# A change to a kernel

A Trainium2 kernel in Tile. Each change is traced through the code before it is run; then its result is given, and at the end why.

## The inputs

From the reference program:

~~~python
D_MODEL = 1024
BATCH = 1
SEQ = 512
DEPTH = 1
N_HEADS = 8
N_KV_HEADS = 2
HEAD_DIM = 64
GQA_GROUP = N_HEADS // N_KV_HEADS
ATTN_DIM = N_HEADS * HEAD_DIM
KV_DIM = N_KV_HEADS * HEAD_DIM
WINDOW = 128
ATTN_BLOCK = 128
ROT_DIM = HEAD_DIM // 4
ROPE_THETA = 500000.0
CONV_DIM = D_MODEL // 2
CONV_WIDTH = 3
SPLIT_SIZES = (ATTN_DIM, KV_DIM, KV_DIM, CONV_DIM, CONV_DIM, CONV_DIM, D_MODEL, D_MODEL)
PROJ_WIDTH = sum(SPLIT_SIZES)
SPLIT_POINTS = tuple(int(v) for v in np.cumsum(SPLIT_SIZES)[:-1])
N_GROUPS = 4
EXPERTS_PER_GROUP = 8
N_EXPERTS = N_GROUPS * EXPERTS_PER_GROUP
TOP_K = 2
D_FF_EXPERT = D_MODEL // 4
MOE_BLOCK = 128
NORM_EPS = 1e-6
MASK_VALUE = -1e30
DEPTH_2 = 2
GRID_W = 64
Q_BLOCK = 128
ROPE_THETA_2 = 10000.0
EPS = 1e-6
A_HEADS = 8
A_KV_HEADS = 2
B_HEADS = 8
B_Q_RANK = 384
B_KV_RANK = 256
B_NOPE = 64
B_ROPE = 32
B_V = 64
C_HEADS = 16
C_WIN_ROWS = 8
C_WIN_COLS = 16
D_FF = 4 * D_MODEL
A_Q = A_HEADS * HEAD_DIM
A_KV = A_KV_HEADS * HEAD_DIM
def setup_inputs(seed=0):
    out = dict(first_inputs(seed))
    for name, value in second_inputs(seed + 1).items():
        if name != "x":
            out[name + "_2"] = value
    return out
def setup_inputs(seed=0):
    import zlib
    import numpy as np
    out = dict(_drawn_inputs(seed))
    spreads = {}
    factors = {'q_norm_g': 7.567,
     'k_norm_g': 8.0,
     'attn_sink': 8.0,
     'b_router_group': 7.907,
     'b_router_expert': 5.142,
     'norm_mix_2': 4.155,
     'ev_a_q_norm_2': 8.0,
     'ev_a_k_norm_2': 8.0,
     'ev_b_q_norm_2': 8.0,
     'ev_b_kv_norm_2': 8.0,
     'od_rpb_2': 7.115}
    for name, (base, spread) in spreads.items():
        noise = np.random.default_rng([zlib.crc32(name.encode()), seed]).standard_normal(out[name].shape)
        drawn = base * np.exp(spread * noise) if base else spread * noise
        out[name] = __import__('jax').numpy.asarray(drawn.astype(out[name].dtype))
    for name, factor in factors.items():
        out[name] = (out[name] * factor).astype(out[name].dtype)
    return out
~~~

## The kernel

This version passes the check below. Parts that the changes do not touch are left out, as marked.

~~~python
from contextlib import ExitStack
import numpy as np
import concourse.bass as bass
import concourse.tile as tile
from concourse import mybir
F32 = mybir.dt.float32
F32R = mybir.dt.float32r
BF = mybir.dt.bfloat16
I32 = mybir.dt.int32
AF = mybir.ActivationFunctionType
OP = mybir.AluOpType
AX = mybir.AxisListType
T = 512
D = 1024
NB = 8
# ... lines 16 to 20 left out
class Core:
    def __init__(self, ctx, tc, aps):
# ... lines 23 to 25 left out
        self.slab = ctx.enter_context(tc.tile_pool(name="slab", bufs=1))
        self.wp = ctx.enter_context(tc.tile_pool(name="wp", bufs=1))
        self.tmp = ctx.enter_context(tc.tile_pool(name="tmp", bufs=1))
        self.ps = ctx.enter_context(tc.tile_pool(name="ps", bufs=1, space=bass.MemoryType.PSUM))
# ... lines 30 to 40 left out
        self.side = []
        self.due = []
        self.ratio = 1.0
        self.raw = {}
        self.spl = {}
    def add_job(self, ap, blocks, split=True, ring=0):
        j = len(self.jobs)
        self.jobs.append((ap, ring))
        gs, off = [], 0
        for w, n in blocks:
            if not split:
                gs.append((off, w * n, w))
                off += w * n
                continue
            while n:
                k = min(n, SPL // w)
                gs.append((off, w * k, w))
                off += w * k
                n -= k
        gs = [(j, o, n, w, split, i == len(gs) - 1) for i, (o, n, w) in enumerate(gs)]
        return gs
    def _dma(self, most=None):
        while self.n_dma < (most or len(self.jobs)):
# ... lines 64 to 78 left out
    def _split(self, upto):
        nc = self.nc
        while self.n_split < len(self.groups) and self.n_split <= upto:
            j, off, n, w, split, last = self.groups[self.n_split]
            if not split or j not in self.raw:
# ... lines 84 to 91 left out
            if last:
                self._free(j)
    def blk_w(self, ahead=NSPL - 1):
        g = self.cur
        j, off, n, w, split, last = self.groups[g]
# ... lines 97 to 112 left out
    def slab_ring(self):
        def take():
            tag = "HL"[self.turns % 2]
            self.turns += 1
            return self.slab.tile([128, 4096], F32, name="es" + tag, tag=tag)
        self.rings[2] = [take, 2, 0]
        self._dma()
    def mark(self, label):
        pass
    def pool(self, es, name, side="left"):
        return es.enter_context(self.tc.tile_pool(name=name, bufs=1, side=side, reuse_waits="tile"))
    def bank(self, tag="acc"):
        bufs = {"acc": 2, "S": 3, "T": 2, "O": 1}[tag]
        return self.ps.tile([128, 512], F32, name="ps" + tag, tag=tag, bufs=bufs)
    def t512(self, dt=F32, tag="t", bufs=7, pool=None):
        return (pool or self.tmp).tile([128, 512], dt, name=tag, tag=tag, bufs=bufs)
    def run(self, main):
        n = 0.0
        for _ in main:
            self.tick()
            n += self.ratio
            while n >= 1:
                n -= 1
                self.step()
        self.mark("rest")
        while self.side or self.due:
            self.tick()
            self.step()
    def later(self, n, f):
        self.due.append([n, f])
    def tick(self):
        self.now += 1
        for e in list(self.due):
            e[0] -= 1
            if e[0] <= 0:
                self.due.remove(e)
                e[1]()
    def step(self):
        if self.side:
            try:
                next(self.side[0])
            except StopIteration:
                self.side.pop(0)
    def mm3(self, acc, wh, wl, xh, xl, first, last):
        nc = self.nc
        nc.tensor.matmul(acc, wh, xh, start=first, stop=False)
        nc.tensor.matmul(acc, wh, xl, start=False, stop=False)
        nc.tensor.matmul(acc, wl, xh, start=False, stop=last)
    def block(self, nk, xh, xl, acc, first=True, last=True, x0=0):
        for k in range(nk):
            wh, wl = self.blk_w()
            self.mm3(acc[:wh.shape[1]], wh, wl, xh[:, x0 + k], xl[:, x0 + k],
                     first and k == 0, last and k == nk - 1)
            yield
    def split(self, src, h, l, scale=None):
        nc = self.nc
        if scale is None:
            nc.scalar.copy(h, src)
            nc.vector.tensor_sub(l, src, h)
        else:
            nc.scalar.activation(h, src, AF.Copy, scale=scale)
            nc.vector.scalar_tensor_tensor(l, src, scale, h, op0=OP.mult, op1=OP.subtract)
# ... lines 175 to 210 left out
    def norm_begin(self, g0):
        H = self.slab.tile([128, NB, T], F32R, name="xh", tag="H")
        L = self.slab.tile([128, NB, T], F32R, name="xl", tag="L")
        s = self.tmp.tile([128, T], F32, name="ss", tag="ss", bufs=1)
        def done(d, xd):
            self.split(xd, H[:, d], L[:, d], self.gains[:, g0 + d:g0 + d + 1])
            self.square(s, xd, d)
        return H, L, s, done
    def square(self, s, x, d):
        if d == 0:
            self.nc.scalar.activation(s, x, AF.Square)
        else:
            q = self.t512()
            self.nc.scalar.activation(q, x, AF.Square)
            self.nc.gpsimd.tensor_add(s, s, q)
GAINS = dict(norm1=0, norm2=8, mix0=16, mix1=24, ffn0=32, ffn1=40, final=48, q=56, k=57, aq=58, ak=59,
# ... lines 227 to 240 left out
def ffn(c, X, H, L, s, finish):
    nc = c.nc
    c.mark("ffn")
    with c.tc.tile_pool(name="ffn", bufs=1, reuse_waits="tile") as pool:
        us = {}
        st = {}
        def evac(acc, uh, ul):
            r = c.t512()
            r2 = c.t512()
            u = c.t512()
# ... lines 251 to 253 left out
            c.split(u, uh, ul)
# ... lines 255 to 261 left out
        def up(ch):
# ... lines 263 to 265 left out
            for f in range(FC):
                acc = c.bank()
                yield from c.block(8, H, L, acc)
                if ch == 0 and f == 0:
                    stats()
                    c.later(4, rows)
                    c.later(4, lambda acc=acc: evac(acc, uh[:, 0], ul[:, 0]))
                else:
                    evac(acc, uh[:, f], ul[:, f])
        def down(ch):
            uh, ul = us.pop(ch)
            for d in range(NB):
                acc = c.bank()
                yield from c.block(FC, uh, ul, acc)
# ... lines 280 to 282 left out
        def main():
            yield from up(0)
            for ch in range(8):
                if ch < 7:
                    yield from up(ch + 1)
                yield from down(ch)
        c.ratio = 1.0
        c.run(main())
def final_norm(c, X, s, out):
    nc = c.nc
    c.mark("final")
    rstd = c.row_tile(c.norm_tokens(s))
    g0 = GAINS["final"]
    for d in range(NB):
        y = c.t512()
        if d % 2 == 0:
            nc.vector.scalar_tensor_tensor(y, X[:, d], c.gains[:, g0 + d:g0 + d + 1], rstd, op0=OP.mult, op1=OP.mult)
        else:
            z = c.t512()
# ... lines 302 to 304 left out
def blocks(w, mb, kb):
    return w.reshape(kb, 128, mb, 128)
def feat(v):
    return np.ascontiguousarray(v.reshape(-1, 128).T)
def lay_ffn(up, down):
    u = blocks(up, 32, 8).transpose(2, 1, 0, 3).reshape(32, 128, 1024)
# ... lines 311 to 313 left out
    for ch in range(8):
        a = u[ch * 4:ch * 4 + 4].reshape(2, 2, 128, 1024).transpose(0, 2, 1, 3).reshape(2, 128, 2048)
        b = dn[ch * 4:ch * 4 + 4].transpose(2, 1, 0, 3).reshape(2, 4, 128, 512).transpose(0, 2, 1, 3).reshape(2, 128, 2048)
        order.append((a, b))
    jobs.append(order[0][0])
    for ch in range(8):
        if ch < 7:
            jobs.append(order[ch + 1][0])
        jobs.append(order[ch][1])
    return np.concatenate(jobs)
class Heads:
    def __init__(self, c, n, cos, sin, mask):
        self.c, self.n, self.cos, self.sin, self.mask = c, n, cos, sin, mask
        self.bank = c.bank("O")
    def take(self, acc, g, b, write):
        c, nc = self.c, self.c.nc
        z = c.t512(tag="z", bufs=4, pool=c.at)
        q = c.t512()
        nc.scalar.activation(z, acc, AF.Copy, scale=g)
# ... lines 333 to 335 left out
        def turn():
            t1 = c.t512()
            t2 = c.t512()
            nc.vector.stream_shuffle(t2, z, self.mask)
            nc.gpsimd.tensor_mul(t1, z, self.cos)
            nc.gpsimd.tensor_mul(t2, t2, self.sin)
            c.later(5, lambda: add(t1, t2))
        def add(t1, t2):
            nc.vector.tensor_add(z, t2, t1)
            write(z)
        c.later(4, sums)
        c.later(2, turn)
# ... lines 348 to 361 left out
    def scale_k(self, r, f, kst, go):
        c, nc = self.c, self.c.nc
        def rows():
# ... lines 365 to 367 left out
            c.later(2, lambda: mul(t))
        def mul(t):
            nc.vector.tensor_mul(r, r, t)
            write_k(c, r, kst)
            c.later(6, go)
        c.later(6, rows)
def v_tokens(c, acc, V, rcol):
    nc = c.nc
    vz = c.t512()
    nc.scalar.copy(vz, acc)
    def turn():
# ... lines 379 to 381 left out
        nc.vector.tensor_mul(V, t.rearrange("p (i f) -> p i f", f=128), rcol[:, :, None].to_broadcast([128, 4, 128]))
    c.later(2, turn)
# ... lines 384 to 389 left out
def write_k(c, r, kst):
# ... lines 391 to 399 left out
    c.later(4, lambda: head(1))
def pairs_attn(c, units, scores, scale, pv, sink=None, lag=2, ready=None):
    nc = c.nc
    steps = [(u, hh, i) for u in units for hh in range(2) for i in range(4)]
    st = {}
    def s_step(u, hh, i):
# ... lines 406 to 411 left out
        src, w = scores(u, hh, i, nm, p)
# ... lines 413 to 416 left out
    def t_step(u, hh, i):
        d = st[u]
        if i == 0:
            d.setdefault("pt", []).append(pv.alloc(u, hh))
        p = d["p"].pop((hh, i))
        kbs = pv.kbs(i)
# ... lines 423 to 428 left out
        if i % 2:
            nc.scalar.copy(pv.dst(d["pt"][hh], i), src)
        else:
            nc.vector.tensor_copy(pv.dst(d["pt"][hh], i), src)
    def sums(d, u):
        sm = d["sm"]
        if sink is not None:
            e = c.at.tile([128, 4, 2], F32, name="es", tag="es", bufs=2)
# ... lines 437 to 441 left out
    def f_step(u):
        d = st.pop(u)
        t = c.bank("T")
        for hh in range(2):
            c.rows(d["rs"][:, :, hh], t, 64 * hh, 64 * hh + 64)
        rb = c.t512()
        nc.scalar.copy(rb, t)
        yield
        o = c.bank("O")
        yield from pv.run(u, d["pt"], o)
        pv.busy = False
        yield
        pv.out(u, o, rb)
        yield
    c.started = n = 0
    exps, turns, ends, end = [], [], [], None
    while n < len(steps) or turns or ends or end:
        old = len(exps)
        go = did = n < len(steps) and len(turns) <= lag and (ready is None or ready(steps[n][0]))
        if go:
            exps.append(s_step(*steps[n]))
            turns.append((c.now, steps[n]))
# ... lines 464 to 466 left out
            yield
# ... lines 468 to 471 left out
        if end is not None:
            did = True
            try:
                next(end)
                yield
# ... lines 477 to 479 left out
        if ripe and not (pv.busy and turns[0][1][1] == 1):
            x = turns.pop(0)[1]
            t_step(*x)
            if x[1:] == (1, 3):
                pv.busy = True
                ends.append((c.now, x[0]))
            yield
        elif not did:
            yield
def w_jobs(c, moe):
# ... lines 490 to 492 left out
    for j in range(8):
        c.groups += c.add_job(a["w_gccp"][j], [(128, 12)])
    for j in range(4):
        c.groups += c.add_job(a["w_in_g"][j], [(128, 16)])
    for j in range(2):
        c.groups += c.add_job(a["w_ap"][j], [(128, 16)])
    next(moe)
    for j in range(4):
        c.groups += c.add_job(a["w_out"][j], [(128, 16)])
WSWAP = list(range(8, 16)) + list(range(8)) + list(range(16, 32))
class WindowPV:
    def __init__(self, c, V, vcol, oh, ol, room):
        self.c, self.V, self.vcol, self.oh, self.ol, self.room = c, V, vcol, oh, ol, room
        self.busy = False
    def kbs(self, i):
        return range(max(0, i - 1), min(3, i + 1) + 1)
    def alloc(self, u, hh):
        return self.room[(2 * u + hh) % 3]
    def dst(self, pt, i):
        k = self.kbs(i)
        return pt[:, 2 * k[0] + i + 1:2 * k[-1] + i + 2:2, :]
    def run(self, u, pt, o):
        nc = self.c.nc
        for kb in range(4):
            q = self.kbs(kb)
            for hh in range(2):
                v = self.vcol(u, hh)
                nc.tensor.matmul(o[64 * hh:64 * hh + 64, q[0] * 128:q[-1] * 128 + 128],
                                 self.V[:, kb, v:v + 64],
                                 pt[hh][:, 3 * kb + q[0] - kb + 1:3 * kb + q[-1] - kb + 2, :],
                                 start=kb == 0, stop=kb == 3, skip_group_check=True)
            yield
    def out(self, u, o, rb):
        t = self.c.t512()
        self.c.nc.vector.tensor_mul(t, o, rb)
        self.c.split(t, self.oh[:, u], self.ol[:, u])
class FullPV(WindowPV):
    def kbs(self, i):
        return range(4)
    def dst(self, pt, i):
        return pt[:, :, i * 128:i * 128 + 128]
    def run(self, u, pt, o):
        for kb in range(4):
            for hh in range(2):
                v = self.vcol(u, hh)
                self.c.nc.tensor.matmul(o[64 * hh:64 * hh + 64], self.V[:, kb, v:v + 64], pt[hh][:, kb],
                                        start=kb == 0, stop=kb == 3, skip_group_check=True)
            yield
def window(c):
    nc, a = c.nc, c.a
    G = c.gains
    c.mark("win")
    H, L, s, _ = c.norm_begin(GAINS["norm1"])
    xin = c.slab.tile([128, NB, T], F32, name="xin", tag="X")
    for d in range(NB):
# ... lines 548 to 551 left out
    for d in range(NB):
        g0 = GAINS["norm1"] + d
        c.split(xin[:, d], H[:, d], L[:, d], G[:, g0:g0 + 1])
        if d in (0, 2, 5, 7):
            c._split((0, 2, 5, 7).index(d))
        c.later(4 + 3 * d, lambda d=d: c.square(s, xin[:, d], d))
    es1, es2, es3 = ExitStack(), ExitStack(), ExitStack()
    pool2 = c.pool(es1, "win2", "right")
    qst = pool2.tile([128, 4, 2, T], F32R, name="qst")
    oh, ol = qst[:, :, 0], qst[:, :, 1]
    chl = pool2.tile([128, 8, T], F32R, name="chl", tag="sga")
    ch, cl = chl[:, :4], chl[:, 4:]
    mg = c.slab.tile([128, NB, T], F32, name="mg", tag="X")
# ... lines 565 to 573 left out
    room = [pool.tile([128, 12, 128], F32, name="pt%d" % i) for i in range(3)]
    V = pool.tile([128, 4, 128], F32, name="V")
    nsink = pool.tile([128, 8], F32, name="nsink")
    nc.vector.tensor_scalar(nsink, G[:, GAINS["sink"]:GAINS["sink"] + 8], -1.0, None, op0=OP.mult)
    st = {}
    def scores(u, hh, i, nm, sm):
# ... lines 580 to 592 left out
    def attn():
        yield from pairs_attn(c, range(4), scores, lambda u, hh, i: st["f"][:, i, 2 * u + hh:2 * u + hh + 1],
                              WindowPV(c, V, lambda u, hh: u // 2 * 64, oh, ol, room),
                              sink=lambda u: G[:, None, GAINS["sink"] + 2 * u:GAINS["sink"] + 2 * u + 2]
                              .to_broadcast([128, 4, 2]))
        es2.close()
    def evac(acc, out=None):
        z = c.t512(tag="z2", bufs=4, pool=pool2) if out is None else out
        nc.vector.tensor_mul(z, acc, st["rstd"])
        return z
    def conv(j, x, y):
        u = c.t512()
        cv = c.t512()
# ... lines 606 to 612 left out
        c.later(3, mid)
        c.later(5, sides)
        return cv
    def gate(j, cv, z):
        co = c.t512()
        nc.gpsimd.tensor_mul(co, cv, z)
        c.later(4, lambda: c.split(co, ch[:, j], cl[:, j]))
# ... lines 620 to 624 left out
    def scales():
# ... lines 626 to 630 left out
        heads.scale_k(st["k"], f[:, :, 0:2], kst, lambda: c.side.append(attn()))
    def keep_k(r):
        st["k"] = r
    def main():
        c.ratio = 0.6
        for m in range(6):
            acc = c.bank()
            yield from c.block(8, H, L, acc)
            if m == 0:
                c.later(24, stats)
                c.later(31, rows)
                heads.take(acc, G[:, GAINS["k"]:GAINS["k"] + 1], 0, keep_k)
            elif m == 5:
                v_tokens(c, acc, V, st["rcol"])
            else:
                heads.take(acc, G[:, GAINS["q"]:GAINS["q"] + 1], m, lambda r, j=m - 1: write_q(c, r, qst[:, j]))
        c.later(2, scales)
        for j in range(4):
            zs = []
            for m in range(3):
                acc = c.bank()
                yield from c.block(8, H, L, acc)
                zs.append(evac(acc))
                if m == 1:
                    cv = conv(j, zs[0], zs[1])
            gate(j, cv, zs[2])
        for d in range(NB):
            acc = c.bank()
            yield from c.block(8, H, L, acc)
            z = evac(acc)
            nc.scalar.activation(z, z, AF.Tanh, scale=0.5)
            acc = c.bank()
            yield from c.block(4, ch, cl, acc)
            nc.vector.scalar_tensor_tensor(mg[:, d], z, 1.0, acc, op0=OP.add, op1=OP.mult)
        for d in range(NB):
            acc = c.bank()
            yield from c.block(8, H, L, acc)
            if d == 0:
                st["sga"] = pool2.tile([128, 8, T], F32, name="sga", tag="sga")
            evac(acc, st["sga"][:, d])
            nc.scalar.activation(st["sga"][:, d], st["sga"][:, d], AF.Tanh, scale=0.5)
    c.run(main())
    sga = st["sga"]
# ... lines 674 to 681 stand in the diff
            yield from c.block(4, oh, ol, acc)
            t = c.t512()
            t2 = c.t512()
            nc.vector.scalar_tensor_tensor(t, sga[:, d], 1.0, acc, op0=OP.add, op1=OP.mult)
# ... lines 686 to 718 stand in the diff
        c.groups += c.add_job(a["ev_a"][j], [(128, 16)])
    c.groups += c.add_job(a["ev_b"], [(128, 16)])
    c.groups += c.add_job(a["ev_ukv"], [(128, 8), (512, 2)])
    for j in range(2):
        c.groups += c.add_job(a["ev_uq"][j], [(128, 12)])
    for j in range(4):
        c.groups += c.add_job(a["ev_out"][j], [(128, 16)])
ASWAP = list(range(16, 32)) + list(range(16))
class Cat:
    def __init__(self, *tiles):
        self.blocks = [t[:, i] for t in tiles for i in range(t.shape[1])]
    def __getitem__(self, ix):
        return self.blocks[ix[1]]
def l0(c, nn, res, norm):
    nc, a, G = c.nc, c.a, c.gains
    H, L, s = nn
    c.mark("l0")
    es = ExitStack()
    pool2 = c.pool(es, "ev2")
    qa = pool2.tile([128, 4, 2, T], F32R, name="qa")
    ob = pool2.tile([128, 4, 2, T], F32R, name="ob")
    es1 = ExitStack()
    pool = c.pool(es1, "ev")
# ... lines 742 to 744 left out
    ptx = c.slab.tile([128, 2, 4, T], F32, name="pt", tag="X")
    room = [ptx[:, 0], ptx[:, 1], pool.tile([128, 4, T], F32, name="pt2")]
# ... lines 747 to 750 left out
    st = {}
    def scores_a(u, hh, i, nm, p):
        h = 2 * u + hh
        t = c.bank("S")
        for part in range(2):
            nc.tensor.matmul(t, qa[:, u, hh, i * 128:i * 128 + 128], kA[:, u // 2, part], start=part == 0, stop=part == 1)
        nc.vector.tensor_reduce(nm, t, axis=AX.X, op=OP.max)
# ... lines 758 to 762 left out
    def scores_b(u, hh, i, nm, p):
# ... lines 764 to 770 left out
        nc.vector.tensor_reduce(nm, t, axis=AX.X, op=OP.max)
        nc.vector.tensor_scalar(nm, nm, st["nfb"][:, i:i + 1], None, op0=OP.mult)
        return t, T
    def latent(n, g0, tag, keep, after):
        ss = c.tmp.tile([128, T], F32, name="ss", tag="ss", bufs=1)
        for m in range(n):
            acc = c.bank()
            yield from c.block(8, H, L, acc)
# ... lines 779 to 792 left out
        c.later(4, scale)
    zkv = {}
    def keep_kv(m, acc, g):
        zkv[m] = c.t512(tag="z", bufs=4, pool=pool)
        nc.scalar.activation(zkv[m], acc, AF.Copy, scale=g)
    def scale_kv():
        def rows():
            t = c.bank("T")
            c.rows(st["rkv"], t)
            def mul():
                for m in range(2):
                    nc.vector.tensor_mul(zkv[m], zkv[m], t)
                c.later(3, lambda: [c.split(zkv[m], ckv[:, 0, m], ckv[:, 1, m]) for m in range(2)])
            c.later(2, mul)
        c.later(6, rows)
    def keep_q(m, acc, g):
        c.split(acc, cq[:, 0, m], cq[:, 1, m], g)
# ... lines 810 to 816 left out
    def scales():
# ... lines 818 to 822 left out
        heads.scale_k(st["k"], f[:, :, 0:2], kA, lambda: c.side.append(
            pairs_attn(c, range(4), scores_a, lambda u, hh, i: st["f"][:, i, 2 * u + hh:2 * u + hh + 1],
                       FullPV(c, VA, lambda u, hh: u // 2 * 64, qa[:, :, 0], qa[:, :, 1], room))))
    def main():
        c.ratio = 2.2
        for m in range(6):
            acc = c.bank()
            yield from c.block(8, H, L, acc)
            if m == 0:
                stats()
                c.later(4, rows)
# ... lines 834 to 836 left out
            else:
                heads.take(acc, G[:, GAINS["aq"]:GAINS["aq"] + 1], m - 1, lambda r, j=m - 2: write_q(c, r, qa[:, j]))
        c.later(5, scales)
        c.mark("l0 latent")
        yield from latent(2, GAINS["bkv"], "rkv", keep_kv, scale_kv)
        csb = pool.tile([128, 2, T], F32, name="csb", tag="cs")
        nc.gpsimd.dma_start(csb, a["evcs"][:, 2:4])
        yield from latent(3, GAINS["bq"], "rq", keep_q, lambda: None)
        c.mark("l0 kr")
        csr = csb[:, 1]
        nc.gpsimd.tensor_mul(csr, csr, st["rstd"])
        acc = c.bank()
        yield from c.block(8, H, L, acc)
        z = c.t512(tag="z", bufs=4, pool=pool)
        kb[0] = c.slab.tile([128, 4, 2, T], F32R, name="kb0", tag="H")
        kb[1] = c.slab.tile([128, 4, 2, T], F32R, name="kb1", tag="L")
        def rope_k(acc=acc, z=z):
            r, o = slice(64, 128), slice(0, 64)
            t = c.t512()
# ... lines 856 to 858 left out
            c.split(z[r], kb[0][r, 0, 0], kb[0][r, 0, 1])
            for h in range(1, 8):
                nc.gpsimd.dma_start(kb[h // 4][r, h % 4], kb[0][r, 0])
        c.later(2, rope_k)
# ... lines 863 to 866 left out
        for m in range(4):
            acc = c.bank()
            yield from c.block(2, ckv[:, 0], ckv[:, 1], acc)
            for hh in range(2):
                r = slice(64 * hh, 64 * hh + 64)
                h = 2 * m + hh
                c.split(acc[r], kb[h // 4][:64, h % 4, 0], kb[h // 4][:64, h % 4, 1])
        w = [c.blk_w(NSPL - 2), c.blk_w(NSPL - 2)]
        c.mark("l0 wait")
        while c.side:
            yield
        VB = pool.tile([128, 4, T], F32, name="VB", tag="kv")
        for i in range(4):
            acc = c.bank()
            for k in range(2):
# ... lines 882 to 886 left out
                yield
            nc.scalar.copy(VB[:, i], acc)
        pv = FullPV(c, VB, lambda u, hh: (2 * u + hh) * 64, ob[:, :, 0], ob[:, :, 1], room)
        c.side.append(pairs_attn(c, range(4), scores_b, lambda u, hh, i: st["fb"][:, i:i + 1], pv,
                                 ready=lambda u: u in qbs))
        c.mark("l0 uq")
        c.ratio = 3
        for u in range(4):
            while u >= 2 and c.started < u - 1:
                yield
            q = pool.tile([128, 2, 2, T], F32R, name="qb", tag="qb", bufs=2)
            for hh in range(2):
                acc = c.bank()
                yield from c.block(3, cq[:, 0], cq[:, 1], acc)
                z = c.t512(tag="z", bufs=4, pool=pool)
# ... lines 902 to 914 stand in the diff
    o["ev_a"] = mblocks(w[:, :1408], [4, 5, 0, 1, 2, 3, 9, 10, 6, 7], 2)
    half = lambda v: np.concatenate([v, v[..., [8, 9, 10, 11, 12, 13, 14, 15, 0, 1, 2, 3, 4, 5, 6, 7,
                                               24, 25, 26, 27, 28, 29, 30, 31, 16, 17, 18, 19, 20, 21, 22, 23]]], axis=-1)
    kr = half(w[:, 1408:]).reshape(8, 128, 2, 1, 32).repeat(2, 3).transpose(1, 0, 2, 3, 4).reshape(128, 1024)
    o["ev_b"] = np.concatenate([mblocks(w[:, :1408], [8], 1)[0], kr], axis=1)
    ukv = i["ev_b_w_ukv_2"][0].reshape(256, 8, 128)
    v = ukv[:, :, 64:].reshape(2, 128, 512).transpose(1, 0, 2).reshape(128, 1024)
    o["ev_ukv"] = np.concatenate([mblocks(ukv[:, :, :64].reshape(256, 512), [0, 1, 2, 3], 4)[0], v], axis=1)
# ... lines 923 to 929 stand in the diff
    tp = perm(t)
    row, col = tp // 64, tp % 64
    cs = np.zeros((4, 128, T), np.float32)
    parts = [rope_consts(10000.0, 32, row), rope_consts(10000.0, 32, col)]
    for x in range(2):
        cs[x] = np.tile(np.concatenate([parts[0][x], parts[1][x]]), (2, 1))
    parts = [rope_consts(10000.0, 16, row), rope_consts(10000.0, 16, col)]
    cos, sin = (np.concatenate([parts[0][x], parts[1][x]]) for x in range(2))
    cs[2] = np.concatenate([np.ones((64, T), np.float32), cos, sin])
    cs[3] = np.concatenate([cos, cos, sin, sin])
    return {"evcs": cs.transpose(1, 0, 2)}
def l1_jobs(c):
# ... lines 942 to 946 left out
    for j in range(4):
        c.groups += c.add_job(a["od_out"][j], [(128, 16)])
def l1(c, nn, res, norm):
    nc, a, G = c.nc, c.a, c.gains
    H, L, s = nn
    c.mark("l1")
    es = ExitStack()
    pool2 = c.pool(es, "od2")
    oh = pool2.tile([128, 8, T], F32R, name="oh")
    ol = pool2.tile([128, 8, T], F32R, name="ol")
    es1 = ExitStack()
    pool = c.pool(es1, "od")
    c.at, c.pbufs, c.pw = pool, 4, 384
    st = {}
    room = [pool.tile([128, 12, 128], F32, name="pt%d" % i) for i in range(3)]
    msk = pool.tile([128, 112], F32, name="msk")
    nc.scalar.dma_start(msk, a["odmask"])
    V = c.slab.tile([128, 4, D], F32, name="V", tag="X")
# ... lines 965 to 982 left out
    qk = {}
    def scores(u, hh, i, nm, sm):
        q, k = qk[u]
# ... lines 986 to 999 left out
    def main():
        load_bias(0)
        bias(0)
        for half in range(2):
            accs = [c.bank(t) for t in (("S", "S", "S", "acc"), ("acc", "T", "T", "O"))[half]]
            for k in range(8):
                wh, wl = c.blk_w()
                for i in range(4):
                    x = [y[:, k, i * 128:i * 128 + 128] for y in (H, L)]
                    nc.tensor.matmul(accs[i], x[0], wh, start=k == 0, stop=False)
                    nc.tensor.matmul(accs[i], x[0], wl, start=False, stop=False)
                    nc.tensor.matmul(accs[i], x[1], wh, start=False, stop=k == 7)
                if half == 0 and k == 2:
                    st["rcol"] = c.norm_tokens(s)
                if half == 0 and k == 5:
                    st["rstd"] = c.row_tile(st["rcol"])
            for i in range(4):
                nc.scalar.activation(V[:, i, half * 512:half * 512 + 512], accs[i], AF.Copy,
                                     scale=st["rcol"][:, i:i + 1])
        c.side.append(pairs_attn(c, range(8), scores, lambda u, hh, i: 1.0,
                                 WindowPV(c, V, lambda u, hh: (2 * u + hh) * 64, oh, ol, room),
                                 ready=lambda u: u in qk))
        c.mark("l1 pairs")
        for u in range(8):
            acc = c.bank()
            yield from c.block(8, H, L, acc)
            while c.started < u - 1:
                yield
            z = c.t512()
            nc.vector.scalar_tensor_tensor(z, acc, 0.125, st["rstd"], op0=OP.mult, op1=OP.mult)
            q = pool.tile([128, 2, T], F32R, name="q", tag="q", bufs=2)
            write_q(c, z, q)
            acc = c.bank()
            yield from c.block(8, H, L, acc)
            z = c.t512()
            nc.vector.tensor_mul(z, acc, st["rstd"])
# ... lines 1036 to 1056 stand in the diff
    return o
def l1_constants():
    qc = np.repeat(np.arange(16), 8)[:, None]
    out = []
    for i, k0, n in ((1, 0, 48), (0, 0, 32), (3, 32, 32)):
        c = 16 * i + qc
        cs = np.clip(c - 8, 0, 48)
        kc = np.arange(k0, k0 + n)[None]
        out.append(np.where((kc >= cs) & (kc < cs + 16), 0, NEG).astype(np.float32))
    return {"odmask": np.concatenate(out, axis=1)}
NE = 32
NP = 16
CAP = 64
NI = 10
def moe_jobs(c):
    gs = {}
    def piece(n, ring):
        w = c.a["e_w"][n // 3]
        o = 2 * (n % 3)
        if ring:
            gs[n] = c.add_job(w[o:o + 2].rearrange("e p n -> p e n"), [(4096, 1)], split=False, ring=ring)
        else:
            gs[n] = sum((c.add_job(w[o + e], [(2048, 1)], split=False, ring=0) for e in range(2)), [])
# ... lines 1080 to 1082 left out
    yield
# ... lines 1084 to 1090 left out
    yield
def moe_order():
    o = []
    for p in range(NP + 1):
        if p < NP:
            o += [3 * p, 3 * p + 1]
        if p:
            o.append(3 * p - 1)
    return o
class Moe:
    def __init__(self, c):
        self.es = ExitStack()
        self.c = c
        self.pool = pool = c.pool(self.es, "moe", "right")
# ... lines 1105 to 1127 left out
    def norm(self):
        c, nc = self.c, self.c.nc
        s = c.tmp.tile([128, T], F32, name="ss", tag="ss", bufs=1)
        self.lacc = c.bank("O")
        c.split(self.wr, self.wh, self.wl)
        g0 = GAINS["norm2"]
        def done(d, xd):
            h, l = c.t512(F32R), c.t512(F32R)
            c.split(xd, h, l, c.gains[:, g0 + d:g0 + d + 1])
            c.square(s, xd, d)
            def pe():
                c.mm3(self.lacc[:36], self.wh[:, d], self.wl[:, d], h, l, d == 0, d == NB - 1)
                t = c.bank("T")
                for b in range(4):
                    nc.tensor.transpose(t[:, b * 128:b * 128 + 128], xd[:, b * 128:b * 128 + 128], c.ident)
                hr = c.t512()
                nc.scalar.copy(hr, t)
                nc.scalar.dma_start(self.hrows.rearrange("(b p) d -> p b d", p=128)[:, :, d * 128:d * 128 + 128],
                                    hr.rearrange("p (b d) -> p b d", d=128))
            c.later(4, pe)
        return None, None, s, done
    def small(self, name, *shape, dt=F32):
        return self.pool.tile([128, *shape], dt, name=name)
    def first(self, name, src, mx, desc, n):
# ... lines 1152 to 1156 left out
        nc.vector.tensor_reduce(vm, v, axis=AX.X, op=OP.max)
# ... lines 1158 to 1160 left out
    def route(self, s):
        c, nc = self.c, self.c.nc
        rcol = c.norm_tokens(s)
        lg = c.t512()
# ... lines 1165 to 1174 left out
        nc.vector.tensor_reduce(gm, gl, axis=AX.X, op=OP.max)
        eg = self.small("eg", 4, 4)
        nc.vector.tensor_sub(eg, gl, gm[:, :, None].to_broadcast([128, 4, 4]))
        og = self.first("og", gl, gm, self.d4, 4)
# ... lines 1179 to 1182 left out
        nc.vector.tensor_reduce(ei, sel.rearrange("p b (g e) -> p b e g", e=8), axis=AX.X, op=OP.add)
        m1 = self.small("m1", 4)
        m2 = self.small("m2", 4)
        nc.vector.tensor_reduce(m1, ei, axis=AX.X, op=OP.max)
        o1 = self.first("o1", ei, m1, self.d8, 8)
        e2 = self.small("e2", 4, 8)
        nc.vector.scalar_tensor_tensor(e2, o1, -3e38, ei, op0=OP.mult, op1=OP.add)
        nc.vector.tensor_reduce(m2, e2, axis=AX.X, op=OP.max)
        o2 = self.first("o2", e2, m2, self.d8, 8)
# ... lines 1192 to 1214 left out
    def gates(self):
# ... lines 1216 to 1218 left out
        nc.vector.tensor_reduce(cm, pt[:, 128:160], axis=AX.X, op=OP.max)
# ... lines 1220 to 1227 left out
        nc.vector.tensor_reduce(gs, eg, axis=AX.X, op=OP.add)
# ... lines 1229 to 1255 left out
    def onehot(self, n, pos):
        oh = self.pool.tile([128, 4, 4, CAP], BF, name="oh", tag="oh", bufs=2)[:, :, :2 * n]
        self.c.nc.vector.tensor_tensor(oh, self.iota[:, None, None, :CAP].to_broadcast([128, 4, 2 * n, CAP]),
                                       pos[:, :, :, None].to_broadcast([128, 4, 2 * n, CAP]), op=OP.is_equal)
        return oh
    def slots(self, n, oh, idc, idg):
        c, nc = self.c, self.c.nc
        t = c.bank("T")
        self.pick(oh, t, 0, 2, [[self.tok[:, b]] * n for b in range(4)])
        si = self.pool.tile([128, 4, 2], F32, name="st", tag="st", bufs=2)[:, :n]
# ... lines 1266 to 1268 left out
    def pick(self, oh, t, o, w, cols):
        for pp in range(len(cols[0])):
            for b in range(4):
                self.c.nc.tensor.matmul(t[:, o + pp * w:o + pp * w + w],
                                        oh[:, b, 2 * pp:2 * pp + 2, :].rearrange("p e s -> p (e s)"), cols[b][pp],
                                        start=pp == 0 and b == 0, stop=b == 3, skip_group_check=True)
    def slots2(self, n, oh, info, gate, rs):
        c, nc = self.c, self.c.nc
        t = c.bank("T")
        self.pick(oh, t, 0, NI, [[info[:, b, pp] for pp in range(n)] for b in range(4)])
        si = self.pool.tile([128, 4, NI], F32, name="si", tag="si", bufs=2)[:, :n]
        nc.vector.tensor_copy(si, t[:, :NI * n].rearrange("p (a b) -> p a b", b=NI))
        nc.vector.tensor_reduce(gate[0:64], si[0:64, :, 0:3], axis=AX.X, op=OP.add)
        nc.vector.tensor_reduce(gate[64:128], si[64:128, :, 3:6], axis=AX.X, op=OP.add)
        nc.vector.tensor_reduce(rs, si[:, :, 6:9], axis=AX.X, op=OP.add)
    def gather(self, idg):
        xg = self.pool2.tile([128, D], F32, name="xg", tag="xg", bufs=2)
        self.c.nc.gpsimd.indirect_dma_start(out=xg, out_offset=None, in_=self.hrows,
                                            in_offset=bass.IndirectOffsetOnAxis(ap=idg, axis=0))
# ... lines 1288 to 1301 left out
        acc = c.bank("S")
# ... lines 1303 to 1340 left out
        acc = c.bank("S")
# ... lines 1342 to 1347 left out
    def beyond(self, X):
# ... lines 1349 to 1352 left out
        with tc.If(most > CAP):
# ... lines 1354 to 1357 left out
            with tc.For_i(0, NP, 1) as i:
# ... lines 1359 to 1363 left out
                for r in range(1, T // CAP):
# ... lines 1365 to 1369 left out
                    oh = self.onehot(1, ps.rearrange("p (b e) -> p b e", e=2))
                    self.slots(1, oh, idc, idg)
                    self.slots2(1, oh, info, gate, rs)
# ... lines 1373 to 1382 left out
                    Y = c.slab.tile([128, 2, D], F32R, name="by", tag="H")
                    self.down(ht, wd, gate, [Y[:, 0], Y[:, 1]])
                    C = c.slab.tile([128, T], F32R, name="bc", tag="L")
                    nc.vector.tensor_scalar(C, self.iota, idc, None, op0=OP.is_equal)
                    for d in range(NB):
# ... lines 1388 to 1391 left out
def moe(c, X, nn, next_g):
    nc = c.nc
    c.mark("moe")
    m = c.moe
    m.pool2 = c.pool(m.es, "moe2")
    c.rings[3] = [m.early, 2, 0]
    c._dma()
    m.route(nn[2])
# ... lines 1400 to 1415 left out
    def w():
        release()
        j, r = c.take_raw()
        held.append(j)
# ... lines 1420 to 1422 left out
        held.append(j)
        return [r, r2]
    def release():
        while held:
            c._free(held.pop(0))
    comb = lambda q, d: m.comb(X, d, [(Y[q], C[q]), (Y[q + 1], C[q + 1])])
    c.mark("experts")
# ... lines 1430 to 1432 left out
    for p in range(NP + 1):
# ... lines 1434 to 1445 left out
        ds = [] if q < 0 else list(range(4)) if o % 2 == 0 else list(range(4, 8))
# ... lines 1447 to 1465 left out
    for d in range(NB):
        if d == 0:
            c.mark("lastcomb")
            nn = c.norm_begin(next_g)
            comb(NP - 2, 0)
        if d < NB - 1:
            comb(NP - 2, d + 1)
        nn[3](d, X[:, d])
        nc.sync.dma_start(c.xdr[:, d], X[:, d])
    m.es.close()
    return nn[:3]
def lay_moe(i):
    o = {}
    wr = np.concatenate([i["w_router_group"][0], i["w_router_expert"][0]], axis=1)
    o["w_r"] = wr.reshape(8, 128, 36).transpose(1, 0, 2)
    o["rbias"] = np.broadcast_to(np.concatenate([i["b_router_group"][0], i["b_router_expert"][0]]), (128, 36))
    gu = np.concatenate([i["w_gate_e"][0], i["w_up_e"][0]], axis=2)
    gu = gu.reshape(NP, 2, 2, 4, 128, 512).transpose(0, 2, 1, 4, 3, 5).reshape(NP, 4, 128, 2048)
    dn = i["w_down_e"][0].reshape(NP, 2, 2, 128, 1024).transpose(0, 1, 3, 2, 4).reshape(NP, 2, 128, 2048)
    o["e_w"] = np.concatenate([gu, dn], axis=1)
# ... lines 1486 to 1492 left out
    m[:, 644:652] = [8, 7, 6, 5, 4, 3, 2, 1]
    for b in range(4):
        m[:, 652 + 2 * b] = p + 1
        m[:, 653 + 2 * b] = 128 * b
    return {"mcst": m}
def feat3(w):
    return np.concatenate([feat(r) for r in w], axis=1)
def perm(x):
    return x.reshape(x.shape[:-1] + (8, 64)).swapaxes(-1, -2).reshape(x.shape)
def mblocks(w, order, per):
    kb = w.shape[0] // 128
# ... lines 1504 to 1509 stand in the diff
    o["w_in_a"] = mblocks(w, [4, 0, 1, 2, 3, 5, 10, 14, 6, 11, 15, 7, 12, 16, 8, 13, 17, 9], 2)
    o["w_gccp"] = np.concatenate([mblocks(w, list(range(26, 34)), 1),
# ... lines 1512 to 1518 stand in the diff
    return o
def lay_gains(i):
    two = lambda v: np.concatenate([v, v])[:, None]
    cols = [feat(i["norm1_g"][0]), feat(i["norm2_g"][0]), feat(i["norm_mix_2"][0]), feat(i["norm_mix_2"][1]),
            feat(i["norm_ffn_2"][0]), feat(i["norm_ffn_2"][1]), feat(i["final_norm_2"]),
            two(i["q_norm_g"][0]), two(i["k_norm_g"][0]), two(i["ev_a_q_norm_2"][0]), two(i["ev_a_k_norm_2"][0]),
            feat(i["ev_b_q_norm_2"][0]), feat(i["ev_b_kv_norm_2"][0]), feat3(i["conv_w"][0]), feat(i["conv_b"][0]),
            np.broadcast_to(i["attn_sink"][0], (128, 8))]
    return np.concatenate(cols, axis=1)
def rope_consts(theta, dim, pos):
    inv = np.power(np.float64(np.float32(theta)), (-np.arange(0, dim, 2, dtype=np.float32) / np.float32(dim)).astype(np.float64))
    ang = (pos.astype(np.float32)[None, :] * inv.astype(np.float32)[:, None]).astype(np.float64)
    cos, sin = np.cos(ang), np.sin(ang)
    return np.concatenate([cos, cos]).astype(np.float32), np.concatenate([-sin, sin]).astype(np.float32)
def constants():
# ... lines 1534 to 1545 left out
    o.update(moe_constants())
    o.update(l0_constants())
    o.update(l1_constants())
    o["wmask"] = np.where(np.abs(j[None] - 128 - p[:, None]) <= 128, 0, NEG).astype(np.float32)
    return o
def layout(i):
    i = {k: np.asarray(v) for k, v in i.items()}
    o = {"gains": lay_gains(i)}
    for f in (lay_window, lay_moe, lay_l0, lay_l1):
        o.update(f(i))
    for l in range(2):
        o["ffn%d" % l] = lay_ffn(i["ffn_w_up_2"][l], i["ffn_w_down_2"][l])
    o.update(constants())
    return {k: np.ascontiguousarray(v, dtype=np.float32) for k, v in o.items()}
def body(ctx, tc, a):
# ... lines 1561 to 1571 left out
    c.xdr = c.dram.tile([128, NB, T], F32, name="xdr")
    c.xdr2 = c.dram.tile([128, NB, T], F32, name="xdr2")
    X, nn = window(c)
    nn = moe(c, X, nn, GAINS["mix0"])
    X, nn = l0(c, nn, lambda d: c.xdr[:, d], lambda: c.norm_begin(GAINS["ffn0"]))
# ... lines 1577 to 1582 left out
    ffn(c, X, *nn, fin0)
    X, nn = l1(c, box["n"][:3], lambda d: c.xdr2[:, d], lambda: c.norm_begin(GAINS["ffn1"]))
# ... lines 1585 to 1587 left out
    ffn(c, X, *nn, fin1)
    final_norm(c, X, s, a["out"])
def kernel(**inputs):
    import concourse.bacc as _bacc
    from concourse.bass_utils import run_bass_kernel_spmd as _run
    nc = _bacc.Bacc("TRN2", target_bir_lowering=False, num_devices=1)
    arrays = layout(inputs)
    a = {n: nc.dram_tensor(n, v.shape, mybir.dt.from_np(v.dtype), kind="ExternalInput").ap() for n, v in arrays.items()}
    a["out"] = nc.dram_tensor("out", (128, NB, T), F32, kind="ExternalOutput").ap()
# ... lines 1597 to 1599 left out
    o = r.results[0]["out"].transpose(1, 0, 2).reshape(D, 64, 8)
    return np.ascontiguousarray(o.transpose(2, 1, 0).reshape(1, T, D))
~~~

## The check

Each version is built for the chip and then run in the instruction-level simulator with its race detector on. The run must end, and the outputs must be finite and agree with the reference within bounds. A version can fail by a data race, a semaphore race, a deadlock, NaN or inf, wrong values, a read of memory that it has not written, or a refusal by the build. The simulator fills memory that was never written with NaN and refuses most reads of bytes that still belong to an earlier tile. Tile gives a tile its slot at its first write; tiles of one tag take their slots in the order in which the code first writes them, while other ready work may be reordered; a deadlock over slots is found when the kernel is built. The race detector takes semaphore waits and drains, with what follows from them, as order. Queue order serves between TensorE's matmuls and transposes, except in the row-tile case below; on another engine it does not order a compute instruction's write after an earlier compute instruction's read, whatever the distance. It also counts as data races, when nothing orders them, two engines on one PSUM bank and 32-partition quadrant, reads included; two matmuls from different row tiles of one tiling mode into one bank and quadrant; and two Pool instructions in which different Q7 cores both read or both write the same 16 partitions, the cores being counted from each operand's start partition. A wait on an engine's compute instruction covers its earlier compute instructions. Most reads of SBUF or PSUM bytes last written under another tensor's name are refused, padding included.

## Change 1, to the kernel above

~~~diff
--- before.py
+++ after.py
@@ -674,8 +674,14 @@
     pool3 = c.pool(es3, "win3")
     mh = pool3.tile([128, NB, T], F32R, name="mh")
     ml = pool3.tile([128, NB, T], F32R, name="ml")
-    xres = load_res(c, pool3, lambda d: a["xP"][:, d])
+    xres = pool3.tile([128, NB, T], F32, name="xres")
+    load_res(c, {d: xres[:, d] for d in range(NB)}, lambda d: a["xP"][:, d])
     c.slab_ring()
+    nn = {}
+    def start():
+        es1.close()
+        c.moe = Moe(c)
+        return c.slab.tile([128, NB, T], F32, name="x", tag="X"), {d: xres[:, d] for d in range(NB)}
     def main2():
         for d in range(NB):
             acc = c.bank()
@@ -686,33 +692,36 @@
             nc.gpsimd.tensor_add(t2.rearrange("p (c r) -> p r c", r=8), t.rearrange("p (r c) -> p r c", r=8),
                                  mg[:, d].rearrange("p (r c) -> p r c", r=8))
             c.later(3, lambda d=d, t2=t2: c.split(t2, mh[:, d], ml[:, d], 0.5))
+        yield from outproj(c, mh, ml, start, lambda: c.moe.norm(), nn)
     c.run(main2())
-    es1.close()
-    m = c.moe = Moe(c)
-    X = c.slab.tile([128, NB, T], F32, name="x", tag="X")
-    nn = outproj(c, mh, ml, X, xres, m.norm)
     es3.close()
-    return X, nn
-def load_res(c, pool, res):
-    xr = pool.tile([128, NB, T], F32, name="xres")
+    return nn["x"], nn["n"][:3]
+def load_res(c, xr, res):
+    for d, t in xr.items():
+        c.nc.gpsimd.dma_start(t, res(d))
+    return xr
+def outproj(c, mh, ml, start, norm, nn):
+    nc = c.nc
+    c.mark("out")
+    accs = [c.bank(), c.bank()]
+    for acc in accs:
+        yield from c.block(7, mh, ml, acc, last=False)
+    while c.side or c.due:
+        yield
+    c.mark("out2")
+    X, xr = start()
     for d in range(NB):
-        c.nc.gpsimd.dma_start(xr[:, d], res(d))
-    return xr
-def outproj(c, mh, ml, X, xr, norm):
-    nc = c.nc
-    nn = {}
-    c.mark("out")
-    def main():
-        c.ratio = 0
-        for d in range(NB):
+        if d < 2:
+            acc = accs[d]
+            yield from c.block(1, mh, ml, acc, first=False, x0=7)
+        else:
             acc = c.bank()
             yield from c.block(8, mh, ml, acc)
-            if d == 0:
-                nn["n"] = norm()
-            nc.vector.tensor_add(X[:, d], acc, xr[:, d])
-            nn["n"][3](d, X[:, d])
-    c.run(main())
-    return nn["n"][:3]
+        if d == 0:
+            nn["n"] = norm()
+        nc.vector.tensor_add(X[:, d], acc, xr[d])
+        nn["n"][3](d, X[:, d])
+    nn["x"] = X
 def l0_jobs(c):
     a = c.a
     for j in range(5):
@@ -902,13 +911,18 @@
                 nc.vector.tensor_mul(z, acc, csb[:, 0])
                 c.split(z, q[:, hh, 0], q[:, hh, 1])
             qbs[u] = q
+        yield from outproj(c, Cat(qa[:, :, 0], ob[:, :, 0]), Cat(qa[:, :, 1], ob[:, :, 1]),
+                           lambda: after_attn(c, es, es1, res), norm, nn)
+    nn = {}
     c.run(main())
+    es.close()
+    return nn["x"], nn["n"][:3]
+def after_attn(c, es, es1, res):
+    xr = load_res(c, {d: c.t512() for d in range(2)}, res)
     es1.close()
-    xr = load_res(c, c.pool(es, "evx"), res)
-    X = c.slab.tile([128, NB, T], F32, name="x", tag="X")
-    nn = outproj(c, Cat(qa[:, :, 0], ob[:, :, 0]), Cat(qa[:, :, 1], ob[:, :, 1]), X, xr, norm)
-    es.close()
-    return X, nn
+    t = c.pool(es, "xr").tile([128, NB - 2, T], F32, name="xr")
+    xr.update(load_res(c, {d: t[:, d - 2] for d in range(2, NB)}, res))
+    return c.slab.tile([128, NB, T], F32, name="x", tag="X"), xr
 def lay_l0(i):
     o = {}
     w = i["ev_w_in_2"][0]
@@ -923,7 +937,7 @@
     uq = i["ev_b_w_uq_2"][0].reshape(3, 128, 8, 96)
     uq = np.concatenate([uq[..., :64], half(uq[..., 64:])], axis=-1)
     o["ev_uq"] = uq.reshape(3, 128, 2, 4, 128).transpose(2, 1, 3, 0, 4).reshape(2, 128, 1536)
-    o["ev_out"] = mblocks(i["ev_w_out_2"][0], list(range(8)), 2)
+    o["ev_out"] = lay_out(i["ev_w_out_2"][0])
     return o
 def l0_constants():
     t = np.arange(T)
@@ -1036,21 +1050,19 @@
             k = pool.tile([128, 2, 2, T], F32R, name="k", tag="k", bufs=2)
             write_k(c, z, k)
             c.later(9, lambda u=u, x=(q, k): qk.__setitem__(u, x))
+        yield from outproj(c, oh, ol, lambda: after_attn(c, es, es1, res), norm, nn)
     c.ratio = 1.6
+    nn = {}
     c.run(main())
-    es1.close()
-    xr = load_res(c, c.pool(es, "odx"), res)
-    X = c.slab.tile([128, NB, T], F32, name="x", tag="X")
-    nn = outproj(c, oh, ol, X, xr, norm)
     es.close()
-    return X, nn
+    return nn["x"], nn["n"][:3]
 def lay_l1(i):
     o = {}
     w = i["od_w_qkv_2"][0]
     v = w[:, 2048:].reshape(2, 4, 128, 2, 512)
     o["od_v"] = v.transpose(3, 0, 2, 1, 4).reshape(4, 128, 2048)
     o["od_qk"] = mblocks(w, [x for p in range(8) for x in (p, 8 + p)], 2)
-    o["od_out"] = mblocks(i["od_w_out_2"][0], list(range(8)), 2)
+    o["od_out"] = lay_out(i["od_w_out_2"][0])
     r = np.zeros((4, 15, 4, 64), np.float32)
     r[:, :, :, 16:47] = i["od_rpb_2"][0].reshape(4, 4, 15, 31).transpose(0, 2, 1, 3)[:, ::-1, :, ::-1]
     o["rpb"] = r
@@ -1504,6 +1516,11 @@
     b = w.reshape(kb, 128, -1, 128).transpose(2, 1, 0, 3)[order]
     n = len(order) // per
     return b.reshape(n, per, 128, kb * 128).transpose(0, 2, 1, 3).reshape(n, 128, per * kb * 128)
+def lay_out(w):
+    o = mblocks(w, list(range(8)), 2)
+    b = o[0].reshape(128, 2, 8, 128)
+    o[0] = np.concatenate([b[:, :, :7].reshape(128, -1), b[:, :, 7].reshape(128, -1)], axis=1)
+    return o
 def lay_window(i):
     w = i["w_in"][0]
     o = {}
@@ -1512,7 +1529,7 @@
                                   mblocks(i["w_conv_proj"][0], list(range(8)), 1)], axis=2)
     o["w_in_g"] = mblocks(w, list(range(18, 26)), 2)
     o["w_ap"] = mblocks(i["w_attn_proj"][0], list(range(8)), 4)
-    o["w_out"] = mblocks(i["w_out"][0], list(range(8)), 2)
+    o["w_out"] = lay_out(i["w_out"][0])
     xT = i["x"][0].T.reshape(8, 128, 512).transpose(1, 0, 2)
     o["xT"] = xT
     o["xP"] = perm(xT)
~~~

### Trace

1. Hunks in order.
 - `window`: `xres` becomes a named tile in `pool3`. `start()` closes `es1`, builds `Moe` and takes the slab tile `x` (tag X). `outproj` is appended to `main2` as a generator.
 - `load_res`/`outproj`: takes a dict of residual pieces. Two `acc` banks are opened first with `block(7, ..., last=False)`. A wait on `c.side or c.due` follows, then `start()`, then k = 7 for d = 0, 1 and ordinary blocks for d = 2..7.
 - `l0` and `after_attn`: `outproj` runs inside `main` on `Cat(qa, ob)`. Two residual pieces go into `c.t512()` and six into a pool `xr`.
 - `l1`: the same, on `oh`, `ol`.
 - `lay_out`: reorders job 0 of the three output weights.

2. Does `lay_out` match the order in which `blk_w` hands out blocks? `o[0]` is [128, 2048], viewed as `b` [128, 2, 8, 128]. `b[:, :, :7]` gives 14 blocks: d0 k0..6, then d1 k0..6. `b[:, :, 7]` gives d0 k7, then d1 k7. The consumer takes 7 + 7 + 1 + 1, and then 8 each for d = 2..7. Total per job is still 16 blocks of 128 columns, and it closes.

3. Accumulation flags. `block(7, first=True, last=False)` starts at k = 0. `block(1, first=False, x0=7)` has `first and k == 0` False and sets stop. Each bank has one open group, and both `acc` buffers are distinct banks, so neither start clears the other's bits. The Trainium skill's PSUM page limits the clear to the bank holding the output. Closed.

4. Do the held `acc` banks block the side work? The printed attention code asks for `"S"`, `"T"` and `"O"`, and `Moe.norm` takes `"O"`. No printed callback pending during the wait takes `acc`. From d = 2 on, `c.bank()` needs the slot of d = 0, whose reader `tensor_add(X[:, d], acc, xr[d])` has been issued by then. No cycle shows.

5. Window: is each `mh[:, k]` written in the trace before its read? Each d ends with `c.later(3, ... split(t2, mh[:, d], ...))`. The d = 6 split runs at the third tick, inside the four yields of d = 7's block. So mh[:, 0..6] are issued before `outproj` starts. The d = 7 split runs at tick 3 of the 14 new trips, and k = 7 is read only after `while c.side or c.due`. Closed by the 7/1 division.

6. Window pool order: `es1.close()` now comes before all of `outproj`'s second half, but after every `sga`, `oh`, `ol` reader in `main2` is traced, because those sit in the d loop. `Moe` opens on the right side as before. `Moe.norm`'s `c.later(4, pe)` calls are drained by the tail of `run`. Closed.

7. `l1`: `outproj(c, oh, ol, ...)` reads `oh[:, k]`, `ol[:, k]` for k = 0..6 before the drain of `c.side`. These are written only by `pv.out(u, o, rb)`, through `self.c.split(t, self.oh[:, u], self.ol[:, u])`, one unit at a time, in the side generator. Has unit 6 reached `pv.out` when the k = 6 matmul of the first bank is traced? Nothing in `outproj` asks. The loop `while c.side or c.due` stands after both `block(7)` calls. The answer lies in counting trips.

8. Start of unit 6. Its `ready` is `u in qk`, set by `c.later(9, ...)` after u = 6's second block. In u = 7 the first block gives 8 ticks. If the wait `while c.started < u - 1` passes at once, the ninth tick is the first yield of the second block. From there to the k = 6 read there are 8 trips of that block plus 6 yields of `outproj` (k = 0..5): 14 trips. At `c.ratio = 1.6` that is 22.4 steps, 23 at most with the carried fraction.

9. Could the `started` wait give more time? The assignment to `c.started` is left out, but its use fixes its sense. `q` and `k` have two buffers, so u = 7's tiles need unit 5's score reads issued. Leaving a non-empty wait means unit 5's scores have just ended or unit 6 has just begun. The same 8 + 6 trips then follow, with unit 5's remaining turns and end also to be worked off. The bound of step 8 is not loosened materially.

10. Steps that unit 6 needs before `pv.out`. `steps` has 8 entries per unit, each costing one yield after `s_step` and one after `t_step`: 16. `f_step` yields once after `rb`, four times in `WindowPV.run`, and once after `pv.busy = False`. Each is followed by the caller's `yield`. So six more steps pass, and `pv.out` runs in the 23rd at the very earliest.

11. The 23rd step needs no idle turn at all. But `turns.append((c.now, steps[n]))` and `ends.append((c.now, x[0]))` carry a tick stamp, and `ripe` is tested before a turn is taken. The line setting the age is left out; any age at all adds idle yields. Also, unit 5 has 16 trips × 1.6 = 25.6 steps between its own readiness and unit 6's, so little slack exists for it to be finished. Best case is 23 needed against 22.4 mean available, with no delay allowed. The read of `oh[:, 6]` is therefore traced ahead of its write on any realistic count.

12. What does an early read do? Tile draws dependencies from access history. A read with no earlier write gets no wait on the later split, and the later split is merely ordered after it. The tile already has its slot from unit 0's write, so there is no cycle. The matmul reads a slice of `oh` that nobody has written under that name. Those bytes are either NaN fill or what an earlier layer left in that pool space, and the check refuses a read of the latter.

13. `l0` has the same shape and runs earlier. `Cat` makes k = 4, 5, 6 the slices ob[:, 0..2], written by `pv.out` of units 0..2. The qa half is closed, because `while c.side: yield` under "l0 wait" drains the first attention. Unit 0 is ready after 6 trips of the uq loop. With no waits, the k = 6 read is at trip 24 + 6 = 30, so 24 trips × 3 = 72 steps. Three units need about 69 with no idling, and unit 3, ready at trip 24, adds its own `s_step` and `t_step` yields before unit 2's end completes. Unit 0 also idles at its tail until unit 1 is ready at trip 12. So `ob[:, 2]` is probably read early as well; this one is closer than `l1`.

14. Remaining places. `after_attn` issues the d = 0, 1 loads into `tmp` tiles of tag `t` (7 buffers), and opens pool `xr` only after `es1.close()` frees `ev` or `od`. All attention users are drained by then. `xr[d]` is [128, 512] for every d. `nn` is bound before `c.run(main())`, so the closure finds it. These close.

15. Weighing. Layout, flags, banks and pools hold. The fault is that `block(7)` reads attention outputs before the side generator has produced unit 6 in `l1`, and likely unit 2 in `l0`. It concerns trace order, so no schedule mends it. The first sign should be a refused read of unwritten bytes or another tile's bytes in `ob` or `oh`; NaN on the way is the lesser alternative. What remains for a pass is the unseen lines of `pairs_attn`.

Verdict before the run: it reads memory that it has not written, or goes out of bounds (chance of passing: 14 in 100).

### Result

The version read memory that it had not written, or went out of bounds.

~~~text
RuntimeError: Attempt to read data for sbuf tensor ob_5670 (id: 796) accessed memory that's potentially conflicting with
  - y_3192 (line 1463, 
~~~

## Trying a fix

Steps 12 and 13 found it: ob_5670 is the ob of l0, read by a block(7) matmul while its bytes still belong to y_3192. Line 1463 belongs to y_3192; the message is cut there. Step 7 names the same slip for oh in l1; both need a wait per k.

~~~diff
--- before.py
+++ after.py
@@ -504,4 +504,5 @@
     def __init__(self, c, V, vcol, oh, ol, room):
         self.c, self.V, self.vcol, self.oh, self.ol, self.room = c, V, vcol, oh, ol, room
+        c.outs = 0
         self.busy = False
     def kbs(self, i):
@@ -527,4 +528,5 @@
         self.c.nc.vector.tensor_mul(t, o, rb)
         self.c.split(t, self.oh[:, u], self.ol[:, u])
+        self.c.outs = u + 1
 class FullPV(WindowPV):
     def kbs(self, i):
@@ -693,5 +695,5 @@
                                  mg[:, d].rearrange("p (r c) -> p r c", r=8))
             c.later(3, lambda d=d, t2=t2: c.split(t2, mh[:, d], ml[:, d], 0.5))
-        yield from outproj(c, mh, ml, start, lambda: c.moe.norm(), nn)
+        yield from outproj(c, mh, ml, start, lambda: c.moe.norm(), nn, free=NB)
     c.run(main2())
     es3.close()
@@ -701,10 +703,13 @@
         c.nc.gpsimd.dma_start(t, res(d))
     return xr
-def outproj(c, mh, ml, start, norm, nn):
+def outproj(c, mh, ml, start, norm, nn, free=0):
     nc = c.nc
     c.mark("out")
     accs = [c.bank(), c.bank()]
     for acc in accs:
-        yield from c.block(7, mh, ml, acc, last=False)
+        for k in range(7):
+            while k >= c.outs + free:
+                yield
+            yield from c.block(1, mh, ml, acc, first=k == 0, last=False, x0=k)
     while c.side or c.due:
         yield
@@ -913,5 +918,5 @@
             qbs[u] = q
         yield from outproj(c, Cat(qa[:, :, 0], ob[:, :, 0]), Cat(qa[:, :, 1], ob[:, :, 1]),
-                           lambda: after_attn(c, es, es1, res), norm, nn)
+                           lambda: after_attn(c, es, es1, res), norm, nn, free=4)
     nn = {}
     c.run(main())
~~~

Each early k now waits until the unit that writes its slice has passed out, in l0 from k = 4 and in l1 from k = 0; the constructor resets the count between attentions. Weight order and start flags stay the same. Each waiting yield still advances the side work. The remaining risk lies later: the xr pieces in tag t, the closing of es1, or a left-out user of an acc bank in l1. Chance of passing: 80 in 100.

The patched version passed the check.

The run confirms that the waits on `c.outs` clear the refusal; the patched version was not run on a chip. The patch cures the fault: each early k is read after its unit's write. The early projection stays, but the second `acc` bank's ready slices wait behind the first bank's. The `l1` gate, with `free` at 0, was not tested alone, so the fault there is not proven by a run.

## Why change 1 failed

The deciding rule, that most reads of SBUF or PSUM bytes last written under another tensor's name are refused, is the check's. In the kernel before the change, `c.run(main())` emptied `side` before `outproj` was called, so every slice had its write by then.

A chip would be harmed. By the Trainium skill's architecture page, engines are ordered only through semaphores. The read that is traced first gets no wait on the split that writes its slice, and Tile orders that split after the read, so the matmul would multiply stale bytes.

The trace in hindsight. Steps 7, 12 and 13 decided the case and hold in what they find. One sentence of step 13 does not follow from the printed lines: from trip 6 to trip 12 there are 18 steps, and unit 0 alone has 16 + 7 = 23 yields to make, so whether it idles until unit 1 is ready rests on the left-out age behind `ripe`. The recount for l0 gives 24 trips times 3, or 72 steps, against 48 + 7 + 7 + 6 yields with the write in the 69th step, before any idling.

Step 11 says too much with "any age at all adds idle yields": `len(turns) <= lag` lets up to three turns ripen while further scores are issued, so a short age need not cost an idle yield.

Steps 9, 11 and 13 rested on left-out lines (`c.started`, the age behind `ripe`). The result settles that `ob` is read too early, while which slice stays open. The l1 fault was not run, since l0 stopped first; the patched version gates both places.

To carry over. When a consumer is moved into a generator that runs beside its producer, check for each slice read that something makes the trace wait until the producer has issued that slice's write; Tile adds no wait for a write traced later.
